# A change to a kernel

A Trainium2 kernel in raw Bass. Each change is traced through the code before it is run; then its result is given, and at the end why.

## The inputs

From the reference program:

~~~python
D_MODEL = 1024
BATCH = 1
SEQ = 256
DEPTH = 2
CTX_LEN = 256
GRID_W = 64
N_MOD = 9
D_FF = 2816
NORM_EPS = 1e-6
RWKV_HEAD = 64
D_RWKV = 3 * D_MODEL // 4
RWKV_HEADS = D_RWKV // RWKV_HEAD
DECAY_RANK = 64
ICLR_RANK = 64
GATE_RANK = 128
DECAY_SCALE = 0.606531
GN_EPS = 64e-5
D_FOURIER = D_MODEL // 4
FOURIER_GROUPS = 4
FOURIER_GROUP = D_FOURIER // FOURIER_GROUPS
D_A_IN = 3 * D_RWKV + DECAY_RANK + ICLR_RANK + GATE_RANK
D_EVEN_IN = D_A_IN + D_FOURIER
D_MIX_EVEN = D_RWKV + D_FOURIER
D_CONV = 3 * D_MODEL // 4
CONV_WIDTH = 31
POOL_WIDTHS = (2, 4, 8, 16)
D_POOL = D_MODEL // 4
POOL_GROUP = D_POOL // len(POOL_WIDTHS)
D_ODD_IN = 2 * D_CONV + D_POOL
D_MIX_ODD = D_CONV + D_POOL
DN_ALPHA = (2.0 * DEPTH) ** 0.25
DN_BETA = (8.0 * DEPTH) ** -0.25
LN_EPS = 1e-5
RG_WIDTH = D_MODEL
RG_BLOCKS = 16
RG_BLOCK = RG_WIDTH // RG_BLOCKS
CONV_W = 4
RG_C = 8.0
GLA_HEADS = 4
GLA_DK = (D_MODEL // 2) // GLA_HEADS
GLA_DV = D_MODEL // GLA_HEADS
GLA_RANK = 16
MLA_V = 128
def setup_inputs(seed=0):
    out = dict(first_inputs(seed))
    for name, value in second_inputs(seed + 1).items():
        if name != "x":
            out[name + "_2"] = value
    return out
def setup_inputs(seed=0):
    import zlib
    import numpy as np
    out = dict(_drawn_inputs(seed))
    spreads = {}
    factors = {'ctx': 3.627,
     'c_ctx': 5.616,
     'e_k_k': 6.907,
     'e_gn_w': 6.038,
     'e_gn_b': 8.0,
     'o_conv_b': 8.0,
     'o_cnorm_g': 4.989,
     'o_pool_scale': 3.985,
     'mod_b_2': 4.684,
     'conv_b_2': 8.0,
     'rg_ba_2': 31.733,
     'rg_bx_2': 8.0,
     'gla_wa2_2': 3.402,
     'gla_ba_2': 8.0,
     'gla_norm_g_2': 8.0,
     'q_norm_g_2': 8.0,
     'kv_norm_g_2': 8.0}
    for name, (base, spread) in spreads.items():
        noise = np.random.default_rng([zlib.crc32(name.encode()), seed]).standard_normal(out[name].shape)
        drawn = base * np.exp(spread * noise) if base else spread * noise
        out[name] = __import__('jax').numpy.asarray(drawn.astype(out[name].dtype))
    for name, factor in factors.items():
        out[name] = (out[name] * factor).astype(out[name].dtype)
    return out
~~~

## The kernel

This version passes the check below. Parts that the changes do not touch are left out, as marked.

~~~python
from contextlib import ExitStack
import numpy as np
import concourse.bass as bass
from concourse import mybir
ALU = mybir.AluOpType
ACT = mybir.ActivationFunctionType
AX = mybir.AxisListType
F32 = mybir.dt.float32
I32 = mybir.dt.int32
P = 128
D = 1024
DT = D // P
S = 256
FF = 2816
FT = FF // P
PAIRS = FT // 2
NMOD = 9
MT = NMOD * D // P
PRE = 4
# ... lines 20 to 43 left out
def constant_table():
    parts, at, n = [], {}, 0
    def add(name, a):
        nonlocal n
        full = np.zeros((P, a.shape[1]), np.float32)
        full[:a.shape[0]] = a
        parts.append(full)
        at[name] = (n, a.shape[1])
        n += a.shape[1]
# ... lines 53 to 75 left out
        both = np.concatenate([pick(u) for u in up], 1)
# ... lines 77 to 93 left out
    add("eps", np.tile(np.array([[1e-6, 64e-5, 1e-5 / ALPHA ** 2, 1e-5, 1.0, 0.0, np.pi / 2]]), (P, 1)))
# ... lines 95 to 103 left out
        for of in names:
# ... lines 105 to 109 left out
        self.eng, self.sem, self.n = eng, sem, 0
# ... lines 111 to 117 left out
def build(nc, t, out, table_at, stop=None):
    stop = STOP if stop is None else stop
    with ExitStack() as ctx:
        def sb(name, shape, dt=F32):
            return ctx.enter_context(nc.sbuf_tensor(name, shape, dt))
        def sem(name):
            return ctx.enter_context(nc.semaphore(name))
# ... lines 125 to 127 left out
        X = sb("X", [P, 2, DT, S])
        Y = sb("Y", [P, DT, 2 * S])
# ... lines 130 to 140 left out
        PSF = ctx.enter_context(nc.psum_tensor("PS", [P, 8 * 512], F32))
        PS = [PSF[:, 512 * i:512 * (i + 1)] for i in range(8)]
        NORM_PS, SQ_PS = PS[5], PS[4]
# ... lines 144 to 152 left out
        SQ = Y
        PIECES = 4
# ... lines 155 to 157 left out
        def vec(name, i, n=1):
            a = VEC_AT[name] + i
            return VEC[:, a:a + n]
        ident, ones = tab("ident"), tab("ones")
        eps = {e: tab("eps")[:, k:k + 1] for k, e in enumerate(("rms", "gn", "ln", "rms2", "one", "zero", "halfpi"))}
# ... lines 163 to 168 left out
        s_pre = [sem(f"first_modulation_weights_loaded{i}") for i in range(PRE)]
# ... lines 170 to 174 left out
        s_ev = sem("dense_tile_read")
        s_silu = sem("silu_ready")
        s_sq = sem("squares_ready")
        s_ns = sem("norm_sum_done")
        s_rs = sem("root_ready")
        s_xr = sem("x_ready")
        s_y = sem("y_ready")
        s_yl = sem("y_of_first_sequence_ready")
# ... lines 183 to 188 stand in the diff
        count = {"w": 0, "t": PRE, "silu": 0, "sums": 0}
        def ffn(gu, down, T, groups, mod, k, scale):
            tiles = 2 if T == S else 4
            sec = dict(kind="ffn", gu=gu.rearrange("(k p) n -> p k n", p=P), down=down.rearrange("(k p) n -> p k n", p=P),
                       T=T, groups=groups, w0=count["w"], t0=count["t"], silu0=count["silu"], per=tiles, mod=mod, k=k,
                       scale=scale)
            sec["ends"] = [sec["t0"] + tiles * (j + 1) for j in range(PAIRS)]
            sec["ends"] += [sec["ends"][-1] + 2 * (j + 1) for j in range(4)]
            sec["t1"] = sec["ends"][-1]
            count["w"] += PAIRS + 4
            count["t"] = sec["t1"]
            count["silu"] += FT
            plan.append(sec)
            return sec
        def small_ffn(gu, down, groups, mod, k, scale):
            n_ = PAIRS + 4
            sec = dict(kind="small", gu=gu.rearrange("(k p) n -> p k n", p=P), down=down.rearrange("(k p) n -> p k n", p=P),
                       T=S, groups=groups, w0=count["w"], t0=count["t"], n0=count["sums"], i=count["sums"] // n_, mod=mod,
                       k=k, scale=scale)
            sec["fa0"] = sec["i"] * (3 * PAIRS + 4)
            sec["fd0"] = sec["i"] * (5 * PAIRS + 6 * 4)
            sec["td"] = sec["t0"] + 7 * PAIRS
            sec["ends"] = [sec["t0"] + 7 * (j + 1) for j in range(n_)]
            sec["t1"] = sec["ends"][-1]
            count["w"] += n_
            count["t"] = sec["t1"]
            count["sums"] += n_
            plan.append(sec)
            return sec
# ... lines 218 to 237 left out
        def wide(c, kt, cols=2 * P):
            return wslot(c)[:, 0:kt * cols].rearrange("p (k n) -> p k n", k=kt)
        HT = S // 2
# ... lines 241 to 265 left out
        def block_bank(b, q):
            at = HT * q if b[0] == b[1] else 0
# ... lines 268 to 307 left out
        NT, TQ, CH = 2, RT // 2, 4
# ... lines 309 to 332 left out
        def bank(t, s, g=0):
# ... lines 334 to 397 left out
        def front_at(seq, t0):
            first, middle, last = FRONT[seq]
            at, n = {}, t0
# ... lines 401 to 410 left out
        def rwkv_plan():
            w = t["e_w_in"][0].rearrange("(k p) n -> p k n", p=P)
            def front(seq):
                at, end = front_at(seq, count["t"])
# ... lines 415 to 433 left out
            def ups(sp):
                sp.wait_ge(s_acc, F[1]["group0"])
                sp.dma_start(JUNK[:, :], t["e_ups"][:, 0:D]).then_inc(s_mix, 16)
                sp.dma_start(WUP_REST, t["e_ups"][:, D:2 * RT * P]).then_inc(s_mix, 16)
# ... lines 438 to 440 left out
            def then(sp):
                sp.wait_ge(s_mm, m["pb"]["t1"])
# ... lines 443 to 448 left out
        def proj_pe(pe, mm, sec, rhs, n_y=None):
            idx = sec["t0"]
            for j, (src, tiles) in enumerate(sec["chunks"]):
                c = sec["w0"] + j
                pe.wait_ge(s_w[c % 2], 32 * (c // 2 + 1))
                kt, n_ = src.shape[1], src.shape[2]
                for q in tiles:
# ... lines 456 to 458 left out
                    for k in range(kt):
                        if n_y and idx == sec["t0"] and k % (DT // PIECES) == 0:
                            pe.wait_ge(s_y, n_y - PIECES + 1 + k // (DT // PIECES))
# ... lines 462 to 465 left out
        def rwkv_scan_pe(pe, mm, seq):
# ... lines 467 to 479 left out
            def keys(n, which):
                def at(g, f, q):
# ... lines 482 to 596 left out
        def rwkv_pe(pe, mm, ph):
            m = mixers["rwkv"]
            for seq in range(2):
                sec = m["pa" if seq == 0 else "pb"]
                at = sec["at"]
# ... lines 602 to 760 left out
        def rwkv_act(act, A, link, ph):
# ... lines 762 to 765 left out
            for seq in range(2):
                sec = m["pa" if seq == 0 else "pb"]
                at = sec["at"]
# ... lines 769 to 827 left out
        def rwkv_scan_dve(dve, V, link, seq):
# ... lines 829 to 839 left out
            def first_b(t, n):
                dve.wait_ge(s_pf[t], e_first.after(n, "B0"))
                of = flat(t, 1).rearrange("p (q d e) -> p q d e", q=TQ, d=2)
# ... lines 843 to 924 left out
        def rwkv_keys_pool(pool, seq):
            at = mixers["rwkv"]["pa" if seq == 0 else "pb"]["at"]
# ... lines 927 to 992 left out
        def rwkv_dve(dve, V, link, ph):
# ... lines 994 to 1004 left out
            for seq in range(2):
                sec = m["pa" if seq == 0 else "pb"]
                at = sec["at"]
# ... lines 1008 to 1083 left out
        def proj_add(dve, V, sec, n_xa=0):
# ... lines 1085 to 1133 left out
        def conv_phases(layer):
            m = mixers["conv"]
            sec = m["pin"]
            n_y = n["y"]
# ... lines 1138 to 1228 left out
            n_rs = bump("rs")
# ... lines 1230 to 1324 left out
        def gla_phases(layer):
            m = mixers["gla"]
            n_y, n_xa = n["y"], n["xa"]
# ... lines 1328 to 1437 left out
            def act(act, A, link):
# ... lines 1439 to 1465 left out
                for i in range(24):
# ... lines 1467 to 1498 left out
                    elif i == 18:
                        for g in range(2):
                            act.wait_ge(s_ge, G_SQ - 4 + 4 * g)
                            A(AI[:, 4 * g:4 * g + 4], AR_[:, 4 * g:4 * g + 4], ACT.Square).then_inc(s_ga, 1)
                    elif i in (19, 20):
                        g = i - 19
                        act.wait_ge(s_gm, G_SQ + g + 1)
                        A(RR[:, 2 * g:2 * g + 2], gbank(G_SQ + g)[:, :].rearrange("p (a b) -> p a b", a=2), ACT.Sqrt,
                          bias=eps["rms2"], scale=1.0 / S).then_inc(s_ga, 1)
            def dve(dve, V, link):
                def say(ins, k):
                    ins.then_inc(s_xr, 1)
                    dve.wait_ge(s_xr, k)
# ... lines 1512 to 1607 left out
        QP = region(4864, [NH, S])
# ... lines 1609 to 1628 left out
        def mla_plan():
# ... lines 1630 to 1641 left out
            def first(sp):
                sp.dma_start(POSI[:, :], t["positions_2"][0:1, :].to_broadcast([HD, S])).then_inc(s_pos, 16)
# ... lines 1644 to 1646 left out
        def mla_phases(layer):
            m = mixers["mla"]
            n_y, n_xa = n["y"], n["xa"]
# ... lines 1650 to 1656 left out
            def pe(pe, mm):
# ... lines 1658 to 1666 left out
                pe.wait_ge(s_xr, n_lat)
# ... lines 1668 to 1703 left out
                pe.wait_ge(s_xr, n_rope)
                pe.wait_ge(s_ev, idx)
                def scores(h):
                    if h == 2:
                        pe.wait_ge(s_xr, n_rest)
                    if h >= 3:
                        pe.wait_ge(s_me, 2 * (h - 2))
                    bank = PS[h % 3]
# ... lines 1712 to 1718 left out
                def turned(h):
# ... lines 1720 to 1722 left out
                    bank = PS[3 + h % 2]
# ... lines 1724 to 1727 left out
                def values(h):
# ... lines 1729 to 1731 left out
                    bank = PS[6 + h % 2]
# ... lines 1733 to 1746 left out
            def act(act, A, link):
# ... lines 1748 to 1757 left out
                A(SQM, CQ, ACT.Square).then_inc(s_ma, 1)
# ... lines 1759 to 1763 left out
                for i in range(16):
                    act.wait_ge(s_mm, idx + 1)
                    if i < 8:
                        A(QN[:, i], PS[idx % 4][:, 0:S], ACT.Copy, scale=192 ** -0.5).then_inc(s_ev, 1)
                    else:
                        A(QP[0:HD, i - 8], PS[idx % 4][0:HD, 0:S], ACT.Copy, scale=192 ** -0.5).then_inc(s_ev, 1)
# ... lines 1770 to 1779 left out
                act.wait_ge(s_xr, n_ang)
# ... lines 1781 to 1799 left out
            def dve(dve, V, link):
                def say(ins, k):
                    ins.then_inc(s_xr, 1)
                    dve.wait_ge(s_xr, k)
# ... lines 1804 to 1824 left out
                for g in range(4):
                    dve.wait_ge(s_mm, idx + 1)
                    V.tensor_tensor(QR[h64, 2 * g:2 * g + 2], PS[idx % 4][h64, :].rearrange("p (a b) -> p a b", a=2),
                                    SIN[h64].unsqueeze(1).to_broadcast([HD, 2, S]), ALU.mult).then_inc(s_ev, 1)
# ... lines 1829 to 1835 left out
                for heads, k in ((slice(0, 2), n_rope), (slice(2, NH), n_rest)):
                    of = QP[h64, heads]
# ... lines 1838 to 1870 left out
        mixers = {}
        five, four = [0, 0, 1, 0, 0, 1, 0, 0, 1, 0, 0] + [0, 1, 0, 1], [0, 0, 0, 1, 0, 0, 0, 1, 0, 0, 0] + [0, 1, 0, 1]
        F = [ffn(f1[0], d1[0], 2 * S, [2, 2, 2, 2, 2, 2, 3, 3, 4, 4, 4] + [5, 5, 5, 5], 0, 2, 0.5)]
# ... lines 1874 to 1886 left out
        for sec in F:
            sec["group0"] = group0
            group0 += sum(sec["groups"])
        assert group0 == len(ADA_GROUPS)
        chunk_uses = [used for sec in F[1:] for used in sec["groups"]]
        used_in = [u for u, used in enumerate(chunk_uses) if used]
        fetch = [[] for _ in chunk_uses]
        for g, last in enumerate(used_in[2:], 2):
            free_at = used_in[g - 2] + 1
            for i in range(GROUP):
# ... lines 1897 to 1903 stand in the diff
            n[name] += PIECES if name == "y" else 1
            return n[name]
        def sum_squares(T, scale, e, centred=False):
            seqs = T // S
            for i in range(PIECES):
                ks = slice(DT // PIECES * i, DT // PIECES * (i + 1))
# ... lines 1910 to 1935 stand in the diff
            n_rs = sum_squares(S, 1.0 / D, "ln", centred=True)
# ... lines 1937 to 1943 stand in the diff
        def mixer(name, layer):
            if name in mixers:
                add("gates", layer, 5, 1.0, False)
                if "phases" in mixers[name]:
# ... lines 1948 to 1954 stand in the diff
            norm(0, 1, 2 * S)
            mixer("rwkv", 0)
            if stop == 1:
                return
            norm(0, 2, S, 1)
            feed(1, 0, 2, 0.5)
            norm(1, 0, S, 2)
            feed(2, 1, 0, 0.5)
# ... lines 1963 to 1966 left out
            n_rs = sum_squares(S, 1.0 / D, "rms")
            add("first_sums", 4)
            n["nx"] += PIECES
            x_scales[bump("xa")] = (vec("final_g", 0, DT), None)
            add("layer_norm", n_rs, vec("final_g", 0, DT), None, (2, 0), bump("y"), n["nx"])
            if stop == 2:
                return
            for layer in (2, 3):
                at = 24 * (layer - 2)
                feed(2 * layer, layer, 0, 0.5)
# ... lines 1977 to 1983 stand in the diff
        n_final = n["xa"]
        block = ctx.enter_context(nc.Block())
        @block.sync
        def _(sp):
            sp.dma_start(X[:, :, :, :].rearrange("p s k n -> p (s k n)"), t["xT"]).then_inc(s_x, 16)
            for c in range(PRE):
# ... lines 1990 to 2005 left out
            for sec in plan:
# ... lines 2007 to 2029 left out
                else:
                    if "first" in sec:
                        sec["first"](sp)
                    for j, (src, tiles) in enumerate(sec["chunks"]):
                        c = sec["w0"] + j
                        free(c)
                        kt, n = src.shape[1], src.shape[2]
                        ns = slice(0, n)
                        halves = [(slice(0, kt // 2), ns), (slice(kt // 2, kt), ns)] if kt > 1 else \
                            [(slice(0, 1), slice(0, n // 2)), (slice(0, 1), slice(n // 2, n))]
                        for ks, cs in halves:
                            sp.dma_start(wide(c, kt, n)[:, ks, cs], src[:, ks, cs]).then_inc(s_w[c % 2], 16)
# ... lines 2042 to 2045 left out
            for i in range(PIECES):
                ks = slice(DT // PIECES * i, DT // PIECES * (i + 1))
                sp.wait_ge(s_xa, n_final + 1 + i)
                sp.dma_start(out[:, ks.start * S:ks.stop * S], X[:, 0, ks].rearrange("p k n -> p (k n)")).then_inc(s_out, 16)
            sp.wait_ge(s_out, 16 * PIECES)
        @block.gpsimd
        def _(pool):
# ... lines 2053 to 2061 left out
            def small_ffn(sec):
                for u in range(PAIRS + 4):
                    for g, i in fetch[(PAIRS + 4) * sec["i"] + u]:
                        pool.wait_ge(s_mm, sec["t0"] + 7 * u)
                        row_tile(g, i)
            pool.wait_ge(s_mm, PRE)
            pool.dma_start(C2_ROWS, t["c_2"].to_broadcast([P, D])).then_inc(s_c2, 16)
# ... lines 2069 to 2075 left out
            for i, name in enumerate(("c", "c_2")):
                pool.dma_start(CB[:, i], t[name].to_broadcast([P, D])).then_inc(s_c2, 16)
# ... lines 2078 to 2083 left out
        def _(pe):
# ... lines 2085 to 2097 left out
            def ffn(sec, n_y):
                T, w0, t0, per = sec["T"], sec["w0"], sec["t0"], sec["per"]
                def unit(u, dyn):
                    c = w0 + u
                    n_w = 32 * (c // 2 + 1)
                    pe.wait_ge(s_w[c % 2], n_w if dyn is None else dyn * 16 + n_w)
                    for q in range(2):
                        for g in range(2):
                            idx = t0 + per * u + (2 * q + g if per == 4 else q)
                            bank = PS[idx % 4]
                            if per == 4 or g == 0:
                                wait_bank(idx, None if dyn is None else dyn * per)
                            o = bank[:, :] if per == 4 else bank[:, g * S:(g + 1) * S]
                            for k in range(DT):
                                if u == 0 and q == 0 and g == 0 and k % (DT // PIECES) == 0:
                                    pe.wait_ge(s_y, n_y - PIECES + 1 + k // (DT // PIECES))
                                last = mm(o, gate_up(c)[:, g, k, q * P:(q + 1) * P], Y[:, k, 0:T],
                                          start=(k == 0), stop=(k == DT - 1))
                            if per == 4 or g == 1:
                                last.then_inc(s_mm, 1)
                with steps(pe, 0, PAIRS - 1, 2) as j:
                    for u in range(2):
                        unit(u, j)
                unit(PAIRS - 1, None)
                pe.wait_ge(s_ev, t0 + per * PAIRS)
                td = t0 + per * PAIRS
                with steps(pe, 0, 4, 2) as j:
                    for u in range(2):
                        c = w0 + PAIRS + u
                        pe.wait_ge(s_w[c % 2], j * 16 + 32 * (c // 2 + 1))
                        for q in range(2):
                            idx = td + 2 * u + q
                            wait_bank(idx, j * 2)
                            for k in range(FT):
# ... lines 2132 to 2138 stand in the diff
                    if p == 1:
                        if u:
                            pe.wait_ge(s_fa, fa - 1)
                        else:
# ... lines 2143 to 2166 left out
                for u in range(PAIRS):
# ... lines 2168 to 2170 left out
                    for p in FIRST_ORDER if u == 0 else ORDER:
                        left, right, b = PRODUCT[p]
                        gate_waits(u, p)
                        for q in range(2):
                            for k in range(4):
                                if u == 0 and q == 0 and p < 3 and k % 2 == 0:
                                    pe.wait_ge(s_y, n_y - PIECES + 2 * p - 1 + k // 2)
# ... lines 2178 to 2181 left out
                def down_waits(d, p):
# ... lines 2183 to 2188 left out
                    elif p == 3:
                        pe.wait_ge(s_s4, n_ + 1)
                        pe.wait_ge(s_ev, td + 7 * d)
# ... lines 2192 to 2207 left out
                for d in range(4):
# ... lines 2209 to 2211 left out
                    for p in ORDER:
                        left, right, b = PRODUCT[p]
                        down_waits(d, p)
                        for k in range(PAIRS):
# ... lines 2216 to 2221 stand in the diff
                for k in range(kt):
                    if k % (kt // len(n_sq)) == 0:
                        pe.wait_ge(s_sq, n_sq[k // (kt // len(n_sq))])
                    last = mm(to[:, 0:T], ones, src[:, k, 0:T], start=(k == 0), stop=(k == kt - 1))
                last.then_inc(s_ns, 1)
            pe.wait_ge(s_tab, 16)
            pe.wait_ge(s_sc, 1)
            columns(0)
            columns(1)
            first = True
            for ph in phases:
# ... lines 2233 to 2239 stand in the diff
                        columns(2)
                        columns(3)
                        first = False
                elif ph[0] == "xsum":
                    pe.wait_ge(s_rs, ph[2])
                    for k in range(DT):
                        for q, v in ph[1][k]:
                            pe.wait_ge(q, v)
                        last = mm(NORM_PS[:, 0:S], ones, X[:, 0, k], start=(k == 0), stop=(k == DT - 1))
                    last.then_inc(s_ns, 1)
# ... lines 2250 to 2255 left out
        def _(act):
            A = nc.scalar.activation
            link = Chain(act, s_act)
            def ffn(sec):
                T, t0, per, k0 = sec["T"], sec["t0"], sec["per"], sec["silu0"]
                def gate(f, u, dyn):
                    idx = t0 + (2 * u if per == 4 else u)
                    act.wait_ge(s_mm, idx + 1 if dyn is None else dyn * (per // 2) + (idx + 1))
                    back = t0 + (per // 2) * (u - 1)
                    if dyn is not None:
                        act.wait_ge(s_ev, dyn * (per // 2) + back)
                    elif back > 0:
                        act.wait_ge(s_ev, back)
                    bank = idx if dyn is None else idx + per
                    A(SIL[:, u % 2, 0:T], PS[bank % 4][:, 0:T], ACT.Silu).then_inc(s_silu, 1)
                gate(0, 0, None)
                gate(1, 1, None)
# ... lines 2273 to 2279 stand in the diff
                        norm_scale(A, n_xa)
                    fd = fd0 + 5 * u
                    act.wait_ge(s_mm, product_done(sec, u, 1))
                    act.wait_ge(s_fd, fd - 1 if u else fd)
                    A(halves(C1), both_banks(BX), ACT.Copy).then_inc(s_fa, 1)
                    act.wait_ge(s_mm, product_done(sec, u, 2))
                    if u:
                        act.wait_ge(s_fd, fd - 2)
                    A(halves(S0), both_banks(BX), ACT.Silu).then_inc(s_fa, 1)
                    act.wait_ge(s_fd, fd + 5)
                    A(C12, C12, ACT.Silu).then_inc(s_fa, 1)
                for d in range(4):
                    fd = fd0 + 5 * PAIRS + 6 * d
# ... lines 2293 to 2306 stand in the diff
                    act.wait_ge(s_xr, n_x)
                A(RS[:, 0:T], bank[:, 0:T], ACT.Sqrt, bias=eps[e], scale=scale).then_inc(s_rs, 1)
            def modulated(src, layer, k, n_nx):
                sh = MOD[:, layer, 8 * k:8 * (k + 1)] if k is not None else GS[:, 1]
                for i in range(PIECES):
                    act.wait_ge(s_nx, n_nx - PIECES + 1 + i)
                    for j in range(i * DT // PIECES, (i + 1) * DT // PIECES):
                        ins = A(Y[:, j, src], (Y[:, j, src] if k is not None else X[:, 0, j]), ACT.Identity,
                                bias=sh[:, j:j + 1], scale=GS[:, int(src.start > 0), j:j + 1])
                    ins.then_inc(s_y, 1)
            def rms(layer, k, T, n_rs, g, n_y, n_nx):
                if T > S:
# ... lines 2319 to 2325 stand in the diff
                for i in range(PIECES):
                    act.wait_ge(s_nx, n_nx - PIECES + 1 + i)
                    for j in range(i * DT // PIECES, (i + 1) * DT // PIECES):
                        ins = A(X[:, 0, j], X[:, 0, j], ACT.Identity, bias=b[:, j:j + 1], scale=g[:, j:j + 1])
                    ins.then_inc(s_xa, 1)
            act.dma_start(VEC[:, :], t["vectors"]).then_inc(s_vec, 16)
            act.dma_start(CT[:], t["table"][:, 0:ncols]).then_inc(s_tab, 16)
            for i, name in enumerate(("c", "c_ctx")):
                act.dma_start(CB[:, i], t[name].to_broadcast([P, D])).then_inc(s_cb, 16)
            act.wait_ge(s_vec, 16)
            A(SC[:, 0, :], vec("c", 0, DT), ACT.Silu)
            A(SC[:, 1, :], vec("c_ctx", 0, DT), ACT.Silu).then_inc(s_sc, 1)
            act.wait_ge(s_tab, 16)
            first = True
            for ph in phases:
                if ph[0] == "ffn":
                    act.wait_ge(s_c2, 16)
                    A(C2_ROWS, C2_ROWS, ACT.Silu).then_inc(s_sc, 1)
                    ffn(F[ph[1]])
                elif ph[0] == "small":
# ... lines 2346 to 2352 stand in the diff
                elif ph[0] == "layer_norm":
                    layer_norm(*ph[1:])
                elif ph[0] == "squares":
                    squares(*ph[1:])
                elif ph[0] == "root":
                    root(*ph[1:])
# ... lines 2359 to 2368 left out
        def _(dve):
# ... lines 2370 to 2400 left out
            def first_mods():
# ... lines 2402 to 2408 left out
                dve.wait_ge(s_ev, PRE)
            def gates(layer, k, w, ctx_too):
                for s, m in ((0, layer), (1, 4))[:2 if ctx_too else 1]:
                    g = MOD[:, m, 8 * k:8 * k + 8]
                    if layer < 2:
# ... lines 2414 to 2420 stand in the diff
                    for _ in range(slot):
                        ada(done[0])
                        done[0] += 1
                dve.wait_ge(s_sc, 3)
                for u in range(PAIRS):
                    n_ = sec["groups"][u]
                    for q in range(2):
                        rows(n_ // 2 if q else n_ - n_ // 2)
                        idx = t0 + per * u + (2 * q if per == 4 else q)
                        f = 2 * u + q
                        dve.wait_ge(s_silu, k0 + f + 1)
                        if per == 4:
                            dve.wait_ge(s_mm, idx + 2)
                        up = PS[(idx + 1) % 4][:, :] if per == 4 else PS[idx % 4][:, S:2 * S]
                        V.tensor_tensor(H[:, f, 0:T], SIL[:, q, 0:T], up, ALU.mult).then_inc(s_ev, per // 2)
                gates(0, 2, 0.5, True)
                td = t0 + per * PAIRS
# ... lines 2438 to 2443 stand in the diff
                        for s in range(T // S):
                            ins = V.scalar_tensor_tensor(X[:, s, n], PS[idx % 4][:, s * S:(s + 1) * S], HG[:, s, n:n + 1],
                                                         X[:, s, n], ALU.mult, ALU.add)
                        ins.then_inc(s_ev, 1)
                dve.wait_ge(s_ev, sec["t1"])
# ... lines 2449 to 2451 left out
            def sum1(sec, u):
                c, w = sec["w0"] + u, blocks(sec, u)
                dve.wait_ge(s_w[c % 2], 32 * (c // 2 + 1))
                V.tensor_tensor(w["S1"], w["A21"], w["A22"], ALU.add).then_inc(s_s1, 1)
            def sum2(sec, u):
                w = blocks(sec, u)
                dve.wait_ge(s_s1, sec["n0"] + u + 1)
                V.tensor_tensor(w["S2"], w["S1"], w["A11"], ALU.subtract).then_inc(s_s2, 1)
            def sum3(sec, u):
                w = blocks(sec, u)
                V.tensor_tensor(w["S3"], w["A11"], w["A21"], ALU.subtract).then_inc(s_s3, 1)
            def sum4(sec, u):
                w = blocks(sec, u)
                dve.wait_ge(s_s2, sec["n0"] + u + 1)
                V.tensor_tensor(w["S4"], w["A12"], w["S2"], ALU.subtract).then_inc(s_s4, 1)
# ... lines 2467 to 2469 left out
            def token_sums(b, done, n_, n_y=None):
                if n_y:
                    dve.wait_ge(s_y, n_y - PIECES // 2)
                V.tensor_tensor(b["T1"], b["B12"], b["B11"], ALU.subtract).then_inc(done, 1)
                dve.wait_ge(done, n_ + 1)
                if n_y:
                    dve.wait_ge(s_y, n_y)
                V.tensor_tensor(b["T2"], b["B22"], b["T1"], ALU.subtract).then_inc(done, 1)
# ... lines 2478 to 2484 stand in the diff
                    dve.wait_ge(s_sc, 4)
                def hidden_sums(j):
                    dve.wait_ge(s_ev, t0 + 7 * (j + 1))
# ... lines 2488 to 2525 left out
                if n_xa:
                    dve.wait_ge(s_xa, n_xa)
                for d in range(4):
# ... lines 2529 to 2535 stand in the diff
                    early, late = slice(0, HT), slice(HT, S)
                    def add_to(x, scale, part):
                        return V.scalar_tensor_tensor(x, part, scale, x, ALU.mult, ALU.add)
                    def of(b):
                        return block_bank(b, 0)
                    if more:
# ... lines 2542 to 2547 stand in the diff
                    sum4(sec, u)
                    if more:
                        ada(g, (2,))
                    dve.wait_ge(s_fd, fd + 2)
                    dve.wait_ge(s_mm, product_done(sec, u, 7))
                    V.tensor_tensor(U3[:, early], U3[:, early], of(BZ), ALU.add).then_inc(s_fd, 1)
                    dve.wait_ge(s_fd, fd + 3)
                    link(add_to(x1[:, early], g1, U3[:, early]))
                    add_to(x1[:, early], g1, of(BQ)).then_inc(s_fd, 1)
# ... lines 2557 to 2560 left out
                    V.tensor_tensor(U4[:, early], C1[:, early], of(BY), ALU.add).then_inc(s_fd, 1)
                    dve.wait_ge(s_fd, fd + 5)
                    link(add_to(x1[:, late], g1, U4[:, early]))
                    add_to(x1[:, late], g1, of(BZ)).then_inc(s_fd, 1)
# ... lines 2565 to 2570 stand in the diff
                dve.wait_ge(s_ev, sec["t1"])
            def first_rms(layer, k, T, n_rs, g, n_y, n_nx):
                kt = DT // PIECES
                dve.wait_ge(s_rs, n_rs)
                link(V.reciprocal(RS[:, 0:T], RS[:, 0:T]))
                for i in range(0, DT, kt):
                    for s in range(2):
                        link(V.tensor_tensor(Y[:, i:i + kt, s * S:(s + 1) * S], X[:, s, i:i + kt],
# ... lines 2579 to 2588 left out
                dve.wait_ge(s_y, n_y)
# ... lines 2590 to 2593 left out
            def normed(dst, s, i):
                kt = DT // PIECES
                return V.tensor_tensor(dst, X[:, s, i:i + kt], RS[:, s * S:(s + 1) * S].unsqueeze(1)
                                       .to_broadcast([P, kt, S]), ALU.mult)
            def rms(layer, k, T, n_rs, g, n_y, n_nx):
                kt = DT // PIECES
                scales(layer, k, T, g)
                dve.wait_ge(s_rs, n_rs)
                s = T // S - 1
                link(V.reciprocal(RS[:, s * S:(s + 1) * S], RS[:, s * S:(s + 1) * S]))
                for i in range(0, DT, kt):
                    normed(Y[:, i:i + kt, s * S:(s + 1) * S], s, i).then_inc(s_nx, 1)
                if s:
# ... lines 2607 to 2609 left out
                    for j in range(DT):
                        ins = V.tensor_scalar(Y[:, j, 0:S], Y[:, j, 0:S], GS[:, 0, j:j + 1],
                                              MOD[:, layer, 8 * k + j:8 * k + j + 1], ALU.mult, ALU.add)
                    ins.then_inc(s_yl, 1)
            def center(n_ns, n_x):
                dve.wait_ge(s_ns, n_ns)
                kt = DT // PIECES
                for i in range(PIECES):
                    x = X[:, 0, kt * i:kt * (i + 1)]
# ... lines 2619 to 2625 stand in the diff
                    link(V.scalar_tensor_tensor(GS[:, 0, :], scale, 1.0, g, ALU.add, ALU.mult))
                    if b is None:
                        link(V.tensor_scalar(GS[:, 1, :], sh, 1.0, None, ALU.mult))
# ... lines 2629 to 2644 stand in the diff
                    first_sums(args[0])
                elif kind == "do":
                    if ph[3]:
                        ph[3](dve, V, link)
                elif kind == "mix":
                    mixers[args[0]]["dve"](dve, V, link, ph)
                elif kind == "rms" and args[5] == PIECES:
                    first_rms(*args)
# ... lines 2653 to 2672 left out
    both = np.stack([np.asarray(inputs[name]).reshape(S, DT, P) for name in ("x", "ctx")])
# ... lines 2674 to 2688 left out
~~~

## The check

Each version is built for the chip and then run in the instruction-level simulator with its race detector on. The run must end, and the outputs must be finite and agree with the reference within bounds. A version can fail by a data race, a semaphore race, a deadlock, NaN or inf, wrong values, a read of memory that it has not written, or a refusal by the build. The simulator fills memory that was never written with NaN and refuses most reads of bytes that still belong to an earlier tile. The race detector takes semaphore waits and drains, with what follows from them, as order. Queue order serves between TensorE's matmuls and transposes, except in the row-tile case below; on another engine it does not order a compute instruction's write after an earlier compute instruction's read, whatever the distance. It also counts as data races, when nothing orders them, two engines on one PSUM bank and 32-partition quadrant, reads included; two matmuls from different row tiles of one tiling mode into one bank and quadrant; and two Pool instructions in which different Q7 cores both read or both write the same 16 partitions, the cores being counted from each operand's start partition. A wait on an engine's compute instruction covers its earlier compute instructions. Most reads of SBUF or PSUM bytes last written under another tensor's name are refused, padding included.

## Change 1, to the kernel above

~~~diff
--- before.py
+++ after.py
@@ -183,6 +183,11 @@
         s_nx = sem("normed_piece_ready")
         s_xa = sem("x_scaled")
         s_out = sem("out_written")
+        s_ms = sem("terms_of_mean_added")
+        s_mc = sem("mean_of_six_tiles_subtracted")
+        s_qa = sem("squares_of_six_tiles_added")
+        s_d2 = sem("rest_of_mean_squared")
+        s_lv = sem("variance_ready")
         s_dve = sem("vector_chain")
         s_act = sem("scalar_chain")
         plan = []
@@ -1897,7 +1902,7 @@
                 fetch[free_at + i * (last - free_at) // GROUP].append((F[1]["group0"] + g, i))
         phases = []
         x_scales = {}
-        n = dict(sq=0, ns=0, rs=0, y=0, x=0, nx=0, xa=0)
+        n = dict(sq=0, ns=0, rs=0, y=0, x=0, nx=0, xa=0, qa=0, ms=0)
         def add(kind, *args):
             phases.append((kind, *args))
         def bump(name):
@@ -1910,26 +1915,52 @@
                 add("squares", [X[:, s, ks] for s in range(seqs)], [SQ[:, ks, s * S:(s + 1) * S] for s in range(seqs)],
                     x_waits(ks.stop, n["x"] - PIECES + 1 + i if centred else None))
             bank = SQ_PS if centred else NORM_PS
-            add("sum", T, SQ, DT, [bump("sq") for i in range(PIECES)], n["rs"], bank)
+            n_sq = [bump("sq") for i in range(PIECES)]
+            if done_t[2]:
+                add("added_sum", T, n_sq[-1], n["rs"], done_t[2]["qa"])
+            else:
+                add("sum", T, SQ, DT, n_sq, n["rs"], bank)
             add("root", T, scale, e, bump("ns"), n["y"], n["x"], bank)
             return bump("rs")
+        TERMS, REST2, VAR = Y[:, 0:2, S:2 * S], Y[:, 2, S:2 * S], Y[:, 3, S:2 * S]
+        MEAN_PS, VAR_PS = PS[5], PS[1]
         def x_waits(k=DT, n_x=None):
             n_x = n["x"] if n_x is None else n_x
             left = 7 * ((DT - k) // 2) if done_t[1] else DT - k
             return ([(s_ev, done_t[0] - left)] if done_t[0] > PRE else [(s_x, 16)]) + ([(s_xr, n_x)] if n_x else [])
-        done_t = [PRE, False]
+        done_t = [PRE, False, None]
         def norm(layer, k, T, of=None):
             n_rs = sum_squares(T, 1.0 / D, "rms")
             if of:
                 add("first_sums", of)
             n["nx"] += PIECES if n["y"] else 0
             add("rms", layer, 3 * k, T, n_rs, vec("norm_g", 24 * layer + 8 * k, 8), bump("y"), n["nx"])
-        def feed(i, layer, k, w):
+        def feed(i, layer, k, w, of=None):
             if i:
                 add("gates", layer, 3 * k + 2, w, F[i]["T"] > S)
-            add("ffn" if i == 0 else "small", i, n["y"], n["xa"] if i > 3 else 0)
-            done_t[:] = [F[i]["t1"], i > 0]
+            tail = dict(centred=i > 3, sq=n["sq"], qa=bump("qa"), of=of)
+            if i > 3:
+                tail.update(ms=bump("ms"), ns=bump("ns"), sq=n["sq"])
+                n["sq"] += 3
+            add("ffn" if i == 0 else "small", i, n["y"], n["xa"] if i > 3 else 0, tail)
+            done_t[:] = [F[i]["t1"], i > 0, tail]
         def deepnorm(at, then, of=None):
+            g, b = vec("ln_g_2", at, DT), vec("ln_b_2", at, DT)
+            tail = done_t[2]
+            if tail:
+                add("squares", [X[:, 0, 6:8]], [SQ[:, 6:8, 0:S]], [(s_ev, done_t[0])])
+                n_mean, n_var = bump("ns"), bump("ns")
+                add("late_sums", done_t[0], tail["ms"], tail["qa"], bump("sq"))
+                n["x"] += PIECES
+                n["nx"] += PIECES
+                if then:
+                    x_scales[bump("xa")] = (g, b)
+                add("late_center", n_mean, n_var, tail["ms"], n["x"], g, b, then)
+                add("root", S, 1.0, "ln", None, 0, 0, VAR, tail["ms"])
+                add("layer_norm", bump("rs"), g, b, then, bump("y") if then else None, n["nx"], n["x"])
+                if of:
+                    add("second_sum", of)
+                return
             add("xsum", [x_waits(k + 1) for k in range(DT)], n["rs"], bump("ns"))
             n["x"] += PIECES
             add("center", n["ns"], n["x"])
@@ -1937,7 +1968,6 @@
             if of:
                 add("first_sums", of)
             n["nx"] += PIECES
-            g, b = vec("ln_g_2", at, DT), vec("ln_b_2", at, DT)
             if then:
                 x_scales[bump("xa")] = (g, b)
             add("layer_norm", n_rs, g, b, then, bump("y") if then else None, n["nx"])
@@ -1948,7 +1978,7 @@
                     mixers[name]["phases"](layer)
                 else:
                     add("mix", name, n["y"])
-                done_t[:] = [mixers[name]["t1"], False]
+                done_t[:] = [mixers[name]["t1"], False, None]
         def program():
             norm(0, 0, 2 * S)
             feed(0, 0, 0, 0.5)
@@ -1977,7 +2007,7 @@
                 deepnorm(at, (layer, 3))
                 mixer("gla" if layer == 2 else "mla", layer)
                 deepnorm(at + 8, (layer, 6), 2 * layer + 1)
-                feed(2 * layer + 1, layer, 2, 0.5)
+                feed(2 * layer + 1, layer, 2, 0.5, 6 if layer == 2 else None)
                 deepnorm(at + 16, *(((3, 0), 6) if layer == 2 else (None,)))
         program()
         last_chunk = mixers["rwkv"]["pc"]["w0"] if stop == 1 else F[3]["w0"] if stop == 2 else 10 ** 6
@@ -2132,7 +2162,7 @@
                                 last = mm(PS[idx % 4][:, 0:T], wide(c, FT)[:, k, q * P:(q + 1) * P], H[:, k, 0:T],
                                           start=(k == 0), stop=(k == FT - 1))
                             last.then_inc(s_mm, 1)
-            def small_ffn(sec, n_y):
+            def small_ffn(sec, n_y, tail):
                 t0, td, n0, fa0, fd0, i = [sec[name] for name in ("t0", "td", "n0", "fa0", "fd0", "i")]
                 def gate_waits(u, p):
                     fa, fd = fa0 + 3 * u, fd0 + 5 * u
@@ -2216,6 +2246,33 @@
                             last = mm(block_bank(b, 0), w[left][:, k], HB[right][:, k], start=(k == 0 and p not in (2, 5)),
                                       stop=(k == PAIRS - 1), skip_group_check=p in (2, 5))
                         last.then_inc(s_mm, 1)
+                        if d == 3 and p == 1 and tail["centred"]:
+                            pe.wait_ge(s_ms, tail["ms"])
+                            for k in range(2):
+                                last = mm(MEAN_PS[:, 0:S], ones, TERMS[:, k], start=(k == 0), stop=(k == 1))
+                            last.then_inc(s_ns, 1)
+            def added_sum(T, n_sq, n_rs, n_qa):
+                if n_rs:
+                    pe.wait_ge(s_rs, n_rs)
+                pe.wait_ge(s_qa, n_qa)
+                for k in (0, 1, 6, 7):
+                    if k == 6:
+                        pe.wait_ge(s_sq, n_sq)
+                    last = mm(NORM_PS[:, 0:T], ones, SQ[:, k, 0:T], start=(k == 0), stop=(k == 7))
+                last.then_inc(s_ns, 1)
+            def late_sums(t1, n_ms, n_qa, n_sq):
+                pe.wait_ge(s_qa, n_qa)
+                for k in range(2):
+                    mm(VAR_PS[:, 0:S], ones, SQ[:, k, 0:S], start=(k == 0), stop=False)
+                pe.wait_ge(s_mc, 4 * n_ms)
+                pe.wait_ge(s_ev, t1)
+                for k in (6, 7):
+                    last = mm(MEAN_PS[:, 0:S], ones, X[:, 0, k], start=(k == 6), stop=(k == 7))
+                last.then_inc(s_ns, 1)
+                pe.wait_ge(s_sq, n_sq)
+                for k in (6, 7):
+                    last = mm(VAR_PS[:, 0:S], ones, SQ[:, k, 0:S], start=False, stop=(k == 7))
+                last.then_inc(s_ns, 1)
             def total(T, src, kt, n_sq, n_rs, to):
                 if n_rs:
                     pe.wait_ge(s_rs, n_rs)
@@ -2233,7 +2290,11 @@
                 if ph[0] == "ffn":
                     ffn(F[ph[1]], ph[2])
                 elif ph[0] == "small":
-                    small_ffn(F[ph[1]], ph[2])
+                    small_ffn(F[ph[1]], ph[2], ph[4])
+                elif ph[0] == "added_sum":
+                    added_sum(*ph[1:])
+                elif ph[0] == "late_sums":
+                    late_sums(*ph[1:])
                 elif ph[0] == "sum":
                     total(*ph[1:])
                     if first:
@@ -2273,7 +2334,7 @@
                 with steps(act, 2, FT, 4) as f:
                     for u in range(4):
                         gate(f, u, f)
-            def small_ffn(sec, n_xa):
+            def small_ffn(sec, n_xa, tail):
                 fd0 = sec["fd0"]
                 for u in range(PAIRS):
                     if u == 1 and n_xa:
@@ -2293,14 +2354,22 @@
                     act.wait_ge(s_mm, product_done(sec, PAIRS + d, 1))
                     act.wait_ge(s_fd, fd - 1)
                     A(C1[:, 0:HT], block_bank(BX, 0), ACT.Copy).then_inc(s_fa, 1)
+                if tail["centred"]:
+                    for i in range(3):
+                        act.wait_ge(s_mc, 4 * (tail["ms"] - 1) + i + 1)
+                        A(SQ[:, 2 * i:2 * i + 2, 0:S], X[:, 0, 2 * i:2 * i + 2], ACT.Square).then_inc(s_sq, 1)
+                    A(REST2[:, 0:1], eps["one"], ACT.Sqrt)
             def squares(src, dst, n_wait, kt=DT):
                 for q, w in n_wait:
                     act.wait_ge(q, w)
                 for i, (o, s_) in enumerate(zip(dst, src)):
                     last = A(o, s_, ACT.Square)
                 last.then_inc(s_sq, 1)
-            def root(T, scale, e, n, n_y, n_x, bank):
-                act.wait_ge(s_ns, n)
+            def root(T, scale, e, n, n_y, n_x, bank, n_lv=None):
+                if n_lv:
+                    act.wait_ge(s_lv, n_lv)
+                else:
+                    act.wait_ge(s_ns, n)
                 if n_y:
                     act.wait_ge(s_y, n_y)
                 if n_x:
@@ -2319,7 +2388,7 @@
                     modulated(slice(S, 2 * S), 4, k, n_nx)
                 else:
                     modulated(slice(0, S), layer, k, n_nx)
-            def layer_norm(n_rs, g, b, then, n_y, n_nx):
+            def layer_norm(n_rs, g, b, then, n_y, n_nx, n_x=None):
                 if then:
                     modulated(slice(0, S), None, None, n_nx)
                     return
@@ -2346,7 +2415,10 @@
                     if ph[1] == 1:
                         act.wait_ge(s_c2, 48)
                         A(CB[:, :], CB[:, :], ACT.Silu).then_inc(s_sc, 1)
-                    small_ffn(F[ph[1]], ph[3])
+                    small_ffn(F[ph[1]], ph[3], ph[4])
+                elif ph[0] == "late_center":
+                    act.wait_ge(s_ns, ph[1])
+                    A(REST2, MEAN_PS[:, 0:S], ACT.Square, scale=1.0 / D).then_inc(s_d2, 1)
                 elif ph[0] == "rms":
                     if ph[6] > PIECES:
                         rms(*ph[1:])
@@ -2414,7 +2486,7 @@
                         link(V.tensor_scalar(HG[:, s, :], g, w, None, ALU.mult))
                     else:
                         link(V.tensor_scalar(HG[:, s, :], g, 1.0, w / ALPHA, ALU.add, ALU.mult))
-            def ffn(sec):
+            def ffn(sec, tail):
                 T, t0, per, k0 = sec["T"], sec["t0"], sec["per"], sec["silu0"]
                 done = [sec["group0"]]
                 def rows(slot):
@@ -2438,6 +2510,8 @@
                 for u in range(4):
                     rows(sec["groups"][PAIRS + u])
                     for q in range(2):
+                        if u == 3 and q == 1:
+                            square_terms(T, tail["sq"])
                         n = 2 * u + q
                         idx = td + n
                         dve.wait_ge(s_mm, idx + 1)
@@ -2478,7 +2552,23 @@
                 dve.wait_ge(done, n_ + 2)
                 V.tensor_tensor(b["T4"], b["B21"], b["T2"], ALU.subtract).then_inc(done, 1)
                 V.tensor_tensor(b["T3"], b["B22"], b["B12"], ALU.subtract).then_inc(done, 1)
-            def small_ffn(sec, n_y, n_xa):
+            def square_terms(T, n_sq):
+                dve.wait_ge(s_sq, n_sq + 2)
+                link(V.tensor_tensor(SQ[:, 0:2, 0:T], SQ[:, 0:2, 0:T], SQ[:, 2:4, 0:T], ALU.add))
+                dve.wait_ge(s_sq, n_sq + 3)
+                V.tensor_tensor(SQ[:, 0:2, 0:T], SQ[:, 0:2, 0:T], SQ[:, 4:6, 0:T], ALU.add).then_inc(s_qa, 1)
+            def mean_terms(td):
+                dve.wait_ge(s_ev, td + 21)
+                link(V.tensor_tensor(TERMS, X[:, 0, 0:2], X[:, 0, 2:4], ALU.add))
+                V.tensor_tensor(TERMS, TERMS, X[:, 0, 4:6], ALU.add).then_inc(s_ms, 1)
+            def subtract_mean(n_ns, n_ms):
+                dve.wait_ge(s_ns, n_ns)
+                for i in range(PIECES):
+                    x = X[:, 0, 2 * i:2 * i + 2]
+                    V.scalar_tensor_tensor(x, MEAN_PS[:, 0:S].unsqueeze(1).to_broadcast([P, 2, S]), -1.0 / (6 * P), x,
+                                           ALU.mult, ALU.add).then_inc(s_mc, 1)
+                dve.wait_ge(s_mc, 4 * n_ms)
+            def small_ffn(sec, n_y, n_xa, tail):
                 i, t0, td, n0, fa0, fd0 = [sec[name] for name in ("i", "t0", "td", "n0", "fa0", "fd0")]
                 g = sec["group0"]
                 if i == 0:
@@ -2529,7 +2619,11 @@
                     u = PAIRS + d
                     fa, fd = fa0 + 3 * PAIRS + d, fd0 + 5 * PAIRS + 6 * d
                     more = sec["groups"][u]
+                    if d == 3 and tail["centred"]:
+                        mean_terms(td)
                     sum2(sec, u)
+                    if d == 3 and tail["centred"]:
+                        subtract_mean(tail["ns"], tail["ms"])
                     sum3(sec, u)
                     x0, x1 = X[:, 0, 2 * d], X[:, 0, 2 * d + 1]
                     g0, g1 = HG[:, 0, 2 * d:2 * d + 1], HG[:, 0, 2 * d + 1:2 * d + 2]
@@ -2542,6 +2636,8 @@
                         ada(g, (0, 1))
                     dve.wait_ge(s_mm, product_done(sec, u, 2))
                     add_to(x0[:, early], g0, of(BX)).then_inc(s_fd, 1)
+                    if d == 3:
+                        square_terms(S, tail["sq"])
                     dve.wait_ge(s_fa, fa + 1)
                     dve.wait_ge(s_mm, product_done(sec, u, 6))
                     V.tensor_tensor(U3[:, early], C1[:, early], of(BY), ALU.add).then_inc(s_fd, 1)
@@ -2565,6 +2661,8 @@
                     link(add_to(x0[:, late], g0, U4[:, early]))
                     if d < 3:
                         sum1(sec, u + 1)
+                    elif tail["of"]:
+                        sum1(F[tail["of"]], 0)
                     dve.wait_ge(s_mm, product_done(sec, u, 3))
                     add_to(x0[:, late], g0, of(BW)).then_inc(s_ev, 7)
                 dve.wait_ge(s_fd, fd0 + 5 * PAIRS + 24)
@@ -2619,7 +2717,21 @@
                     V.scalar_tensor_tensor(x, NORM_PS[:, 0:S].unsqueeze(1).to_broadcast([P, kt, S]), -1.0 / D, x,
                                            ALU.mult, ALU.add).then_inc(s_xr, 1)
                 dve.wait_ge(s_xr, n_x)
-            def layer_norm(n_rs, g, b, then, n_y, n_nx):
+            def late_center(n_mean, n_var, n_ms, n_x, g, b, then):
+                norm_scales(g, b, then)
+                dve.wait_ge(s_ns, n_mean)
+                for i in range(3):
+                    if i == 2:
+                        dve.wait_ge(s_ns, n_var)
+                        dve.wait_ge(s_d2, n_ms)
+                        V.scalar_tensor_tensor(VAR, VAR_PS[:, 0:S], 1.0 / D, REST2, ALU.mult, ALU.subtract).then_inc(s_lv, 1)
+                    rest_subtracted(i)
+                dve.wait_ge(s_xr, n_x - 1)
+            def rest_subtracted(i):
+                x = X[:, 0, 2 * i:2 * i + 2]
+                V.scalar_tensor_tensor(x, MEAN_PS[:, 0:S].unsqueeze(1).to_broadcast([P, 2, S]), -1.0 / D, x,
+                                       ALU.mult, ALU.add).then_inc(s_xr, 1)
+            def norm_scales(g, b, then):
                 if then:
                     layer, k = then
                     scale, sh = MOD[:, layer, 8 * (k + 1):8 * (k + 2)], MOD[:, layer, 8 * k:8 * (k + 1)]
@@ -2629,16 +2741,27 @@
                     else:
                         link(V.scalar_tensor_tensor(GS[:, 1, :], scale, 1.0, b, ALU.add, ALU.mult))
                         link(V.tensor_tensor(GS[:, 1, :], GS[:, 1, :], sh, ALU.add))
+            def layer_norm(n_rs, g, b, then, n_y, n_nx, n_x=None):
+                if n_x is None:
+                    norm_scales(g, b, then)
                 dve.wait_ge(s_rs, n_rs)
                 link(V.reciprocal(RS[:, 0:S], RS[:, 0:S]))
                 kt = DT // PIECES
                 for i in range(0, DT, kt):
+                    if n_x and i == DT - kt:
+                        dve.wait_ge(s_xr, n_x)
                     normed(X[:, 0, i:i + kt], 0, i).then_inc(s_nx, 1)
+                    if n_x and i == kt:
+                        rest_subtracted(PIECES - 1)
             dve.wait_ge(s_vec, 16)
             for ph in phases:
                 kind, args = ph[0], ph[1:]
                 if kind == "ffn":
-                    ffn(F[args[0]])
+                    ffn(F[args[0]], args[3])
+                elif kind == "late_center":
+                    late_center(*args)
+                elif kind == "second_sum":
+                    sum2(F[args[0]], 0)
                 elif kind == "small":
                     small_ffn(F[args[0]], *args[1:])
                 elif kind == "first_sums":
~~~

### Trace

1. Hunks in order.
- New semaphores `s_ms`, `s_mc`, `s_qa`, `s_d2`, `s_lv`; new counters `qa`, `ms`.
- `sum_squares` uses `added_sum` when `done_t[2]` is set. New views `TERMS`, `REST2`, `VAR` lie in `Y[:, 0:4, S:2*S]`; `MEAN_PS` is PS[5], `VAR_PS` is PS[1].
- `feed` builds `tail`; `deepnorm` gains a path with `late_sums`, `late_center`, `root`, `layer_norm`, `second_sum`. The mixer clears the tail; one `feed` passes `of=6`.
- PE: a mean matmul in d=3 after p=1; `added_sum`; `late_sums`.
- ACT: three squares and a dummy Sqrt after the down loop; `root` may wait on `s_lv`; a `late_center` read of `MEAN_PS`.
- DVE: `square_terms`, `mean_terms`, `subtract_mean`, early `sum1`, `late_center`, split `layer_norm`.

2. Does `square_terms` in the wide ffn stall? It sits at u=3, q=1, before n=7. Seven down results have been issued, so `s_ev` reaches td+7, with t1 = td+8. The third squares phase waits `done_t[0] - left` with k=6, left = 2, so td+6. Met. It then brings `s_sq` to n_sq+3, the second wait of `square_terms`. `link` orders the two adds, and the second carries `s_qa`. No stall.

3. Does `added_sum` cover all eight tiles? SQ tiles 0 and 1 hold 0+2+4 and 1+3+5. The loop `for k in (0, 1, 6, 7)` adds the rest, with `s_sq` awaited before k=6. The first pair is guarded by `pe.wait_ge(s_qa, n_qa)`, and `qa` is bumped once per feed, matching one increment per feed. The sum is complete.

4. Counters for a feed with i>3. `tail` takes ms and ns, then sq = n["sq"], and n["sq"] grows by 3 for ACT's three tail squares. `deepnorm` bumps `ns` twice and then `sq` once for tiles 6 and 7. PE increments `s_ns` after the six-tile mean, the rest mean, and the variance, in that order. These agree.

5. Is the algebra right? `subtract_mean` takes the mean of six tiles (divisor 6·128 = 768) off all eight tiles, tiles 6 and 7 included, before d=3 adds into them. Afterwards tiles 0..5 sum to zero per token, so the remaining mean is the sum of tiles 6 and 7 over 1024, which `late_sums` forms. The variance is `VAR_PS/D - REST2`, REST2 being that mean squared. This is the centred variance, so the values close.

6. Could d=3 deadlock? DVE: `mean_terms` waits `s_ev` td+21, which is three units of 7 already issued; it increments `s_ms`. PE finishes p=1, waits `s_ms`, issues the mean, increments `s_ns`. DVE meanwhile does `sum2` and waits `s_ns` before `sum3`. This hangs if a product needing the third or fourth sum precedes p=1. The contents of `ORDER` and most of `down_waits` are left out; ACT's first copy in each unit waits on product 1. Nothing printed shows a cycle. ACT's tail squares wait `s_mc`, whose increments come before DVE's `square_terms` wait on `s_sq`, so that pair advances too.

7. Does PS[5] belong to a product block during d=3? The block bank definitions are left out, so this stays undecided. Rewriting it in `late_sums` is covered against `subtract_mean`: `pe.wait_ge(s_mc, 4 * n_ms)` follows all four DVE reads.

8. After the rest mean, who reads `MEAN_PS`, and in what order? PE ends the pair k=6,7 with `last.then_inc(s_ns, 1)`, reaching n_mean. ACT in phase `late_center`:
`act.wait_ge(s_ns, ph[1])`, `A(REST2, MEAN_PS[:, 0:S], ACT.Square, scale=1.0 / D).then_inc(s_d2, 1)`.
Here ph[1] is n_mean. DVE in the same phase: `dve.wait_ge(s_ns, n_mean)`, then i=0 goes straight to `rest_subtracted(0)`, whose input is `MEAN_PS[:, 0:S].unsqueeze(1).to_broadcast(...)`. Both engines read PS[5], partitions 0..127, in all four quadrants.

9. Is there any wait between those two reads? On DVE, `dve.wait_ge(s_d2, n_ms)` stands under `if i == 2`, so it follows the issue of `rest_subtracted(0)` and `rest_subtracted(1)`. On ACT, the wait before the Square is `s_ns`; nothing there waits for `s_xr`. ACT's earlier squares phase waits `s_ev` at done_t[0], which precedes the rest mean. PE's next wait, `s_sq`, is satisfied by ACT's squares of tiles 6 and 7, issued before the Square of `MEAN_PS`, so the variance path orders nothing here either. The Square and trips 0 and 1 are released by the same increment and are unordered on every schedule. The Trainium skill's PSUM page says a ScalarE read with a VectorE read on one bank and quadrant raises `PSUM_COLLISION`, even read against read, and that the readers mostly get wrong data. The check counts it as a data race.

10. Trips 2 and 3: trip 2 comes after the `s_d2` wait, so ACT's Square is finished by then. `rest_subtracted(PIECES - 1)` is later, in `layer_norm` after `s_rs`. Only trips 0 and 1 collide.

11. Remaining places. `VAR` takes one PSUM input and REST2 from SBUF, legal for VectorE. `root` reads VAR after `s_lv`, written by that same instruction. `s_xr` reaches n_x-1 after three trips and n_x after the fourth, awaited before tiles 6 and 7 are normed. ACT's read of X tiles 6 and 7 is ordered before their change through `s_rs`. The `VAR_PS` matmuls wait `s_qa`, which follows ACT's tail squares and thus its earlier reads of PS[1]. `sum1(F[6], 0)` waits its weights, and `second_sum` supplies the S2 half, in place of `first_sums`.

12. Weighing: the arithmetic and the counts hold, and the d=3 order and PS[5]'s use there rest on omitted lines. The certain fault is the pair of reads in step 8, met at the first `deepnorm` after feed 4. The forecast is a data race reported as a PSUM bank conflict between ScalarE and VectorE on PS[5].

Verdict before the run: it fails with a data race (chance of passing: 5 in 100).

### Result

The version failed with a data race.

~~~text
PsumBankConflict: PSUM bank conflict (core 0): Activation READ(PS) and the earlier DVE READ(PS) both use PSUM bank 5, partitions 0-31, and nothing orders them: the earlier instruction is DVE instruction #2079 and engine Activation is only synchronized with DVE instructions through #2074.
Prior Instruction I-23082 : DVE TensorScalarPtr out=[dt.float32@X_set+512:[[4096, 128], [1, 512]]] in=[dt.float32@PS_set+2560:[[4096, 128], [0, 2], [1, 256]], -0.0009765625, dt.float32@X_set+512:[[4096, 128], [1, 512]]] op0=AluOpType.mult reverse0=False op1=AluOpType.add reverse1=False apply_transpose=False is_tensor_scalar_addr=False is_scalar_tensor_tensor=True is_tensor_tensor_scan=False negate_second_output=False  update:S[x_ready]++1
Current Instruction I-18249 : ACT Activation wait:S[norm_sum_done]>=10 out=[dt.float32@Y_set+1280:[[4096, 128], [1, 256]]] in=[dt.float32@PS_set+2560:[[4096, 128], [1, 256]], 0, 0.0009765625, 0] func=ActivationFunctionType.Square  update:S[rest_of_mean_squared]++1
~~~

## Trying a fix

Steps 8 and 9 found it: DVE I-23082 is `rest_subtracted(1)` (X offset 512), Activation I-18249 the Square into `REST2`, released by `norm_sum_done` >= 10; both read bank 5. The repair can place the Square before trip 0, through `s_d2`, which already counts it.

~~~diff
--- before.py
+++ after.py
@@ -2721,8 +2721,8 @@
                 norm_scales(g, b, then)
                 dve.wait_ge(s_ns, n_mean)
+                dve.wait_ge(s_d2, n_ms)
                 for i in range(3):
                     if i == 2:
                         dve.wait_ge(s_ns, n_var)
-                        dve.wait_ge(s_d2, n_ms)
                         V.scalar_tensor_tensor(VAR, VAR_PS[:, 0:S], 1.0 / D, REST2, ALU.mult, ALU.subtract).then_inc(s_lv, 1)
                     rest_subtracted(i)
~~~

The moved wait puts all DVE reads of `MEAN_PS` behind the Square. No cycle arises: the Square needs only `s_ns` at n_mean and earlier ACT work, and `s_d2` rises once per centred tail, as `ms` does. The remaining risk is a hidden fault: the last `rest_subtracted` reads PS[5] after two pieces are released, so an early product of feed 6 could meet it, if its left-out bank is 5. Chance of passing: 73 in 100.

The patched version failed with a data race.

~~~text
RaceCondition: Single-core race (core 0)
WRITE(Y) without proper synchronization with prior op WRITE(Y) which is Activation instruction #866, but this WRITE is only synchronized with Activation instructions through #865.
Prior Instruction I-18245 : ACT Activation out=[dt.float32@Y_set+1280:[[4096, 128], [1, 1]]] in=[dt.float32@CT_set+2509:[[2512, 128], [1, 1]], 0, 1, 0] func=ActivationFunctionType.Sqrt 
Current Instruction I-18249 : ACT Activation wait:S[norm_sum_done]>=10 out=[dt.float32@Y_set+1280:[[4096, 128], [1, 256]]] in=[dt.float32@PS_set+2560:[[4096, 128], [1, 256]], 0, 0.0009765625, 0] func=ActivationFunctionType.Square  update:S[rest_of_mean_squared]++1
~~~

### A second try, on top of the first

The first fault is gone, and another that it hid now shows. Activation I-18245 is the tail's `A(REST2[:, 0:1], eps["one"], ACT.Sqrt)`; I-18249 is the Square that writes all of `REST2`. Both begin at Y offset 1280, so column 0 is written twice. The Sqrt is Activation instruction #866 and increments nothing. The third tail square, counted by `s_sq`, precedes it; `square_terms` waits for that square, and from there order reaches PE and `norm_sum_done` >= 10, hence coverage only through #865. The change added both writes. A repair can let ACT see the Sqrt complete before the Square. Linking the Sqrt at its source on `s_act` does this in both centred tails, and keeps the early Sqrt and its place. The chain's body is left out; likely it increments and then waits.

~~~diff
--- before.py
+++ after.py
@@ -2359,5 +2359,5 @@
                         act.wait_ge(s_mc, 4 * (tail["ms"] - 1) + i + 1)
                         A(SQ[:, 2 * i:2 * i + 2, 0:S], X[:, 0, 2 * i:2 * i + 2], ACT.Square).then_inc(s_sq, 1)
-                    A(REST2[:, 0:1], eps["one"], ACT.Sqrt)
+                    link(A(REST2[:, 0:1], eps["one"], ACT.Sqrt))
             def squares(src, dst, n_wait, kt=DT):
                 for q, w in n_wait:
~~~

The link waits for the Sqrt before ACT goes on, so the Square's write is ordered behind it. The Sqrt needs nothing from another engine, so the wait cannot close a cycle, and `s_act` is counted by the same chain object that ACT hands to the mixers. What remains is the last read of PS[5] in `layer_norm` against an early product of feed 6, and later code that the check has not yet reached. Chance of passing: 77 in 100.

The patched version passed the check.

The run confirms both orders: the Square before trip 0, the Sqrt before the Square. The patches cure both faults; the change stays, but trips 0 and 1 no longer run beside the Square. The first try's "all DVE reads of `MEAN_PS`" is wrong: `subtract_mean` reads it earlier. The second try's "both centred tails" is wrong too: `i > 3` holds for feeds 4 to 7, so there are four centred tails, and the link stands in each. The chain's body and feed 6's bank were guesses at left-out lines; the check found no conflict there. The patched version was not run on a chip.

## Why change 1 failed

The Trainium skill's PSUM page gives the first rule: ScalarE and VectorE reading one bank and quadrant at once collide, unarbitrated, and mostly get wrong data. A chip would be harmed whenever those reads overlap (not run). Before the change, `center` read `NORM_PS` on VectorE, while the centred root took `SQ_PS`, another bank.

The second rule is the check's, as the run shows it: two ScalarE writes to the same bytes need a wait that covers the earlier one, or a drain; queue order does not serve. Before the change, neither the early Sqrt nor `REST2` existed. Whether a chip would ever land these two writes in the wrong order was not tested.

The trace in hindsight. The forecast was right for the first message. Steps 8 and 9 decided it, by setting the two `s_ns` waits side by side and finding `s_d2` only under `if i == 2`; step 10 rightly limits the collision to trips 0 and 1.

The second fault was not named. Step 1 lists the dummy Sqrt, but the trace never compares its output with that of the later Square.

Step 6 rested on the left-out `ORDER` and most of `down_waits`, step 7 on left-out bank definitions, and step 2's `link` on the mostly left-out `Chain`. The patched version keeps `MEAN_PS` on PS[5] and the d=3 mean matmul, so the check finds neither a deadlock nor a conflict there; the chip stays unsettled by that.

To carry over. When a change makes a second engine read a PSUM result, list every engine released by the producer's semaphore and look for a wait between each pair on the same bank and quadrant, reads against reads included. A wait inside a later loop trip does not cover the earlier trips. An instruction issued only for its side effect still writes: check its output against later writes too, on the same engine as well.
